# A change to a kernel

A Trainium2 kernel in raw Bass. Each change is traced through the code before it is run; then its result is given, and at the end why.

## The inputs

From the reference program:

~~~python
D_MODEL = 1024
BATCH = 1
SEQ = 1024
DEPTH = 1
N_MIXERS = 2
N_HGRN = (DEPTH + N_MIXERS - 1) // N_MIXERS
N_CONV = DEPTH // N_MIXERS
HGRN_EXPAND = 128
HGRN_HEADS = D_MODEL // HGRN_EXPAND
HGRN_DK = HGRN_EXPAND
HGRN_FDIM = HGRN_HEADS * HGRN_DK
HGRN_DV = D_MODEL // HGRN_HEADS
HGRN_CHUNK = 64
CONV_WIDTH = 31
FFN_CONV_WIDTH = 3
D_FF = 2816
N_MOD = 6
EPS = 1e-6
kernel_name = "hybrid_hgrn2_conformer_convffn_adaln"
_drawn_inputs = setup_inputs
def setup_inputs(seed: int = 0) -> dict:
    key = jax.random.key(seed)
    ks = jax.random.split(key, 24)
    D, F = D_MODEL, D_FF
    nrm = lambda k, shape, s: jax.random.normal(k, shape, jnp.float32) * s
    return {
        "x": nrm(ks[0], (BATCH, SEQ, D), 1.0),
        "c": nrm(ks[1], (BATCH, D), 1.0),
        "ada_w": nrm(ks[2], (DEPTH, D, N_MOD * D), 0.5 * D ** -0.5),
        "ada_b": nrm(ks[3], (DEPTH, N_MOD * D), 0.02),
        "pre_mix_g": 1.0 + nrm(ks[4], (DEPTH, D), 0.02),
        "post_mix_g": 1.0 + nrm(ks[5], (DEPTH, D), 0.02),
        "pre_ffn_g": 1.0 + nrm(ks[6], (DEPTH, D), 0.02),
        "post_ffn_g": 1.0 + nrm(ks[7], (DEPTH, D), 0.02),
        "hgrn_w_in": nrm(ks[8], (N_HGRN, D, 2 * HGRN_FDIM + 2 * D), D ** -0.5),
        "hgrn_lb_logits": nrm(ks[9], (DEPTH + 1, HGRN_FDIM), 1.0),
        "hgrn_gnorm_g": 1.0 + nrm(ks[10], (N_HGRN, HGRN_DV), 0.02),
        "hgrn_w_out": nrm(ks[11], (N_HGRN, D, D), D ** -0.5),
        "conv_w_in": nrm(ks[12], (N_CONV, D, 2 * D), D ** -0.5),
        "conv_b_in": nrm(ks[13], (N_CONV, 2 * D), 0.02),
        "conv_dw_w": nrm(ks[14], (N_CONV, CONV_WIDTH, D), CONV_WIDTH ** -0.5),
        "conv_dw_b": nrm(ks[15], (N_CONV, D), 0.02),
        "conv_ln_g": 1.0 + nrm(ks[16], (N_CONV, D), 0.02),
        "conv_ln_b": nrm(ks[17], (N_CONV, D), 0.02),
        "conv_w_out": nrm(ks[18], (N_CONV, D, D), D ** -0.5),
        "conv_b_out": nrm(ks[19], (N_CONV, D), 0.02),
        "ffn_w_up": nrm(ks[20], (DEPTH, D, 2 * F), D ** -0.5),
        "ffn_dw_w": nrm(ks[21], (DEPTH, FFN_CONV_WIDTH, 2 * F), FFN_CONV_WIDTH ** -0.5),
        "ffn_dw_b": nrm(ks[22], (DEPTH, 2 * F), 0.02),
        "ffn_w_down": nrm(ks[23], (DEPTH, F, D), F ** -0.5),
    }
def setup_inputs(seed=0):
    import zlib
    import numpy as np
    out = dict(_drawn_inputs(seed))
    spreads = {}
    factors = {'pre_mix_g': 7.453,
     'post_mix_g': 8.0,
     'pre_ffn_g': 20.739,
     'post_ffn_g': 34.09,
     'hgrn_gnorm_g': 8.0,
     'ffn_dw_b': 21.505}
    for name, (base, spread) in spreads.items():
        noise = np.random.default_rng([zlib.crc32(name.encode()), seed]).standard_normal(out[name].shape)
        drawn = base * np.exp(spread * noise) if base else spread * noise
        out[name] = __import__('jax').numpy.asarray(drawn.astype(out[name].dtype))
    for name, factor in factors.items():
        out[name] = (out[name] * factor).astype(out[name].dtype)
    return out
~~~

## The kernel

This version passes the check below. Parts that the changes do not touch are left out, as marked.

~~~python
from contextlib import ExitStack
import concourse.bass as bass
from concourse import mybir
ALU = mybir.AluOpType
ACT = mybir.ActivationFunctionType
F32 = mybir.dt.float32
F32R = mybir.dt.float32r
I32 = mybir.dt.int32
AX_X = mybir.AxisListType.X
P = 128
EPS = 1e-6
BANK = 512
class Tally:
    def __init__(self):
        self.base, self.n = 0, 0
# ... lines 16 to 19 left out
    def now(self):
        return self.base + self.n
    def restart(self, base):
        self.base, self.n = base, 0
def hybrid_layer(nc, x, c, ada_w, ada_b, pre_mix_g, post_mix_g, pre_ffn_g, post_ffn_g,
                 w_in, lb_logits, gnorm_g, w_out, w_up, dw_w, dw_b, w_down, out):
    T, D = x.shape[1], x.shape[2]
    NT = T // P
    KD = D // P
    H = KD
    F = w_down.shape[1]
    FT = F // P
    TH = T // BANK
    LEVELS = 7
    AC = BANK
    JH = KD // 2
    START_PIECES = 2 * D // AC
    PIECES = 6 * D // AC - START_PIECES
    CP = AC // P
    assert T == 1024 and D == 1024 and FT * P == F and NT == 8 and TH == 2 and PIECES == H
    x_rows = x.rearrange("b (n p) d -> (b n) p d", p=P)
    out_rows = out.rearrange("b (n p) d -> (b n) p d", p=P)
# ... lines 42 to 45 left out
    w_down_rows = w_down.rearrange("l (k p) n -> (l k) p n", p=P)
    Q_COL, F_COL, I_COL, G_COL = 0, D, 2 * D, 3 * D
    x1_rows = nc.dram_tensor("x_after_mixer", (NT, P, D), F32, kind="Internal").ap()
    ctx = ExitStack()
    with ctx:
        def sb(name, shape, dt=F32, where=None):
            return (where or ctx).enter_context(nc.sbuf_tensor(name, shape, dt))
        def sem(name):
            return ctx.enter_context(nc.semaphore(name))
# ... lines 55 to 57 left out
        minus_half = sb("minus_half", [P, 8])
# ... lines 59 to 68 left out
        tiny = sb("tiny", [P, 8, 8])
        stat = sb("stat", [P, 8, 8])
        mod_rows = sb("mod_rows", [P, 4, D])
# ... lines 72 to 99 left out
        START_COLS = [v * D + r * AC for r in range(2) for v in range(2)]
# ... lines 101 to 105 left out
        h_f32 = [q_dec[:, 0:BANK], q_dec[:, BANK:T],
# ... lines 107 to 109 left out
        slabs = sb("slabs", [P, 3, D], F32, project)
        WO_EARLY = 5
        wo_early = sb("wo_early", [P, WO_EARLY, 2, D], F32R, project)
        o_split = sb("o_split", [P, 2, 2, KD // 2, P], F32R, project)
        wo_late = sb("wo_late", [P, KD - WO_EARLY, 2, D], F32R, project)
        norm_tile = slabs[:, 0, :]
        def wo_split(k, part):
            return wo_early[:, k, part, :] if k < WO_EARLY else wo_late[:, k - WO_EARLY, part, :]
        project.close()
        mixer.close()
        up = ExitStack()
        up_split = sb("up_split", [P, 2, 2, KD, P], F32R, up)
        up_raw = sb("up_raw", [P, 2, KD, P], F32, up)
        act = sb("act", [P, FT, T], F32, up)
        conv_a, conv_b, sig_a = mod_rows[:, 0, :], mod_rows[:, 1, :], mod_rows[:, 2, :]
        up.close()
        early.close()
        down = ExitStack()
# ... lines 128 to 137 stand in the diff
        UNITS = [(r * (KD // 2) + n, half) for r in range(2) for half in range(2) for n in range(KD // 2)]
        UNIT_BANK = [4, 5, 6, 2, 3] + [4 + u % 3 for u in range(NT + KD - 5)]
        UNIT_BEFORE = [max([v for v in range(u) if UNIT_BANK[v] == UNIT_BANK[u]], default=None)
                       for u in range(NT + KD)]
        vec_in = sem("vec_in")
        dw_in = sem("dw_in")
        x_in = [sem(f"x_in{i}") for i in range(NT)]
        w_in_arrived = [sem(f"w_in_arrived{s}") for s in range(2)]
        start_in = [sem(f"start_in{m}") for m in range(2 * START_PIECES)]
        ada_in = [sem(f"ada_in{s}") for s in range(2)]
        post_in = sem("post_in")
        wo_in = [sem(f"wo_in{s}") for s in range(2)]
        xt_in = [sem(f"xt_in{u}") for u in range(2)]
# ... lines 151 to 158 stand in the diff
        dve_own = sem("dve_own")
        vecs_turned = sem("vecs_turned")
        dw_turned = sem("dw_turned")
        vecs_copied = sem("vecs_copied")
        lb_shifted = sem("lb_shifted")
        lb_exp = sem("lb_exp")
        c_sig = sem("c_sig")
        x_squared = sem("x_squared")
        x_mean = sem("x_mean")
        x_normed = sem("x_normed")
        x_turned = sem("x_turned")
        h_scaled = sem("h_scaled")
        h_split = sem("h_split")
        cond_made = sem("cond_made")
        start_summed = sem("start_summed")
        start_rowed = sem("start_rowed")
        start_copied = sem("start_copied")
        start_turned = sem("start_turned")
# ... lines 177 to 213 left out
        x1_mean = sem("x1_mean")
        x1_normed = sem("x1_normed")
        x1_turned = sem("x1_turned")
        h2_scaled = sem("h2_scaled")
        h2_split = sem("h2_split")
        up_hi = [sem(f"up_hi{s}") for s in range(2)]
        up_lo = [sem(f"up_lo{s}") for s in range(2)]
        upped = [sem(f"upped{s}") for s in range(2)]
        tap0 = [sem(f"tap0{s}") for s in range(2)]
        conved = [sem(f"conved{s}") for s in range(2)]
        a_sig = sem("a_sig")
        gated = sem("gated")
        a_hi = sem("a_hi")
        a_lo = sem("a_lo")
        wd_hi = sem("wd_hi")
        wd_lo = sem("wd_lo")
        downed = sem("downed")
# ... lines 231 to 236 stand in the diff
        block = ctx.enter_context(nc.Block())
        @block.sync
        def _(sp):
            for i, rows in enumerate((c, pre_mix_g, pre_ffn_g)):
                sp.dma_start(vec_rows[i * KD:(i + 1) * KD, :],
                             rows.rearrange("a (k p) -> (a k) p", p=P)).then_inc(vec_in, 16)
            sp.dma_start(vec_rows[3 * KD:5 * KD, :],
                         lb_logits.rearrange("a (k p) -> (a k) p", p=P)).then_inc(vec_in, 16)
            sp.dma_start(vec_rows[5 * KD:7 * KD, :],
                         ada_b[:, 0:2 * D].rearrange("a (k p) -> (a k) p", p=P)).then_inc(vec_in, 16)
            sp.dma_start(vec_rows[7 * KD:VR, :], gnorm_g).then_inc(vec_in, 16)
            sp.dma_start(dw_rows[:, 0:3, :], dw_w.rearrange("a t (n p) -> n (a t) p", p=P)).then_inc(dw_in, 16)
            sp.dma_start(dw_rows[:, 3, :], dw_b.rearrange("a (n p) -> (a n) p", p=P)).then_inc(dw_in, 16)
            def load_w(n, col):
                sp.dma_start(w_raw[:, n % 2, :, :], w_in_cols[:, :, col]).then_inc(w_in_arrived[n % 2], 16)
            def load_piece(p):
                for s in range(2):
# ... lines 254 to 280 left out
            with sp.Fori(0, H - 1) as h:
# ... lines 282 to 292 left out
            for k in range(KD):
# ... lines 294 to 296 left out
                if k == 1:
                    sp.dma_start(slabs[:, 0, :], post_mix_g.broadcast_to((P, D))).then_inc(post_in, 16)
                if k == 3:
                    sp.wait_ge(mods_made, 1)
                    sp.dma_start(slabs[:, 0, :], post_ffn_g.broadcast_to((P, D))).then_inc(post_in, 16)
            sp.wait_ge(wo_lo, KD)
            sp.dma_start(slabs[:, 1, :], x_rows[0]).then_inc(xt_in[0], 16)
            sp.dma_start(slabs[:, 2, :], x_rows[1]).then_inc(xt_in[1], 16)
            with sp.Fori(0, NT // 2 - 1) as ii:
                for u in range(2):
                    sp.wait_ge(x1_made, 2 * ii + u + 1)
                    sp.dma_start(x1_rows[2 * ii + u], mod_rows[:, 1 + u, :]).then_inc(x1_stored[u], 16)
                    sp.dma_start(slabs[:, 1 + u, :], x_rows[2 * ii + u + 2]).then_inc(xt_in[u], 16)
            sp.wait_ge(o_lo[1], NT)
            sp.dma_start(up_raw[:, 0, :, :], w_up_cols[:, :, 0:P]).then_inc(up_in[0], 16)
            sp.dma_start(up_raw[:, 1, :, :], w_up_cols[:, :, F:F + P]).then_inc(up_in[1], 16)
            for u in range(2):
                sp.wait_ge(x1_made, NT - 1 + u)
                sp.dma_start(x1_rows[NT - 2 + u], mod_rows[:, 1 + u, :]).then_inc(x1_stored[u], 16)
            with sp.Fori(0, FT - 1) as j:
                for s in range(2):
                    sp.wait_ge(up_lo[s], j + 1)
                    sp.dma_start(up_raw[:, s, :, :],
                                 w_up_cols[:, :, bass.ds(s * F + P + j * P, P)]).then_inc(up_in[s], 16)
# ... lines 321 to 329 stand in the diff
                    sp.dma_start(wd_raw[:, s, :], w_down_rows[4 * m + s, :, 0:BANK]).then_inc(wd_in[s], 16)
            for s in range(2):
                sp.wait_ge(wd_lo, FT + s - 5)
                sp.dma_start(wd_raw[:, s, :], w_down_rows[FT - 2 + s, :, 0:BANK]).then_inc(wd_in[s], 16)
# ... lines 334 to 350 stand in the diff
            pool.memset(ident[:, :], 0.0).then_inc(pool_own, own.up())
            pool.memset(level_mask[:, :, :], 1.0).then_inc(pool_own, own.up())
            pool.memset(ones[:, :], 1.0).then_inc(consts_made, 1)
            pool.memset(minus_half[:, :], -0.5).then_inc(consts_made, 1)
            pool.wait_ge(pool_own, own.now)
            pool.affine_select(out=ident[:, :], in_=ident[:, :], compare_op=ALU.not_equal, fill=1.0, base=0,
                               pattern=[[-1, P]], channel_multiplier=1).then_inc(consts_made, 1)
            for j in range(LEVELS):
                half = 1 << j
                m = level_mask[:, j, :].rearrange("p (n w) -> p n w", w=half)
                blocks = P // (2 * half)
                pool.affine_select(out=m, in_=m, compare_op=ALU.is_ge, fill=0.0, base=0,
                                   pattern=[[-2 * half, blocks], [0, half]],
                                   channel_multiplier=1).then_inc(pool_own, own.up())
                pool.wait_ge(pool_own, own.now)
                pool.affine_select(out=m, in_=m, compare_op=ALU.is_ge, fill=0.0, base=half - 1,
                                   pattern=[[2 * half, blocks], [0, half]],
                                   channel_multiplier=-1).then_inc(consts_made, 1)
            pool.memset(scores[:, :], 0.0).then_inc(consts_made, 1)
            pool.wait_ge(consts_made, 2)
            for r in range(2):
                some = slice(r * (NT // 2), (r + 1) * (NT // 2))
                pool.wait_ge(x_mean, r + 1)
                pool.tensor_tensor(stat[:, 0, some], tiny[:, 0, some], minus_half[:, 0:NT // 2],
                                   ALU.pow).then_inc(rooted, 1)
            with pool.Fori(0, H) as h:
                pool.wait_ge(o_mean, h + 1)
                pool.tensor_tensor(stat[:, 1, :], tiny[:, 1, :], minus_half[:, :], ALU.pow).then_inc(rooted, 1)
            with pool.Fori(0, NT) as i:
                pool.wait_ge(y_mean, i + 1)
                pool.tensor_tensor(stat[:, 2, 0:1], tiny[:, 2, 0:1], minus_half[:, 0:1],
                                   ALU.pow).then_inc(rooted, 1)
# ... lines 383 to 391 stand in the diff
            for i in range(NT):
                sa.wait_ge(x_in[i], 16)
                if i > 0:
                    sa.wait_ge(x_squared, i)
                sa.activation(pair(0), x_sb[:, i, :], ACT.Square,
                              accum_out=tiny[:, 5, i:i + 1]).then_inc(x_squared, 1)
                if i == 1:
                    sa.wait_ge(lb_shifted, 1)
                    sa.activation(stat[:, 5:7, :], stat[:, 5:7, :], ACT.Exp).then_inc(lb_exp, 1)
                    sa.activation(cond[:, :], vec_cols[:, 0:KD], ACT.Sigmoid).then_inc(c_sig, 1)
            def split_w(n, s, load):
                sa.wait_ge(w_in_arrived[s], 16 * load)
                if not isinstance(n, int) or n >= 2:
                    sa.wait_ge(projected, n - 1)
                sa.activation(w_split[:, s, 0, :, :], w_raw[:, s, :, :], ACT.Copy).then_inc(w_hi, 1)
            def ada_row(p, dst):
                sa.wait_ge(ada_spread, p + 1)
                sa.activation(mod_flat[:, bass.ts(dst, AC)], ps[:, 6, :], ACT.Copy).then_inc(ada_rowed, 1)
            def copy_start(p):
                sa.wait_ge(start_rowed, p + 1)
                sa.activation(start_row, ps[0:1, 7, :], ACT.Copy).then_inc(start_copied, 1)
# ... lines 413 to 415 left out
            for u, (k, half) in enumerate(UNITS):
# ... lines 417 to 421 left out
                for dst in (h_f32[u % 4], hT[:, 0, k, 0:BANK])[:2 - half]:
                    last = sa.activation(dst, ps[:, UNIT_BANK[u], :], ACT.Identity, bias=mix_shift[:, k:k + 1],
# ... lines 424 to 452 left out
            def head_square(h):
                sa.wait_ge(o_ready, h + 1)
                sa.activation(tok[:, :, :].rearrange("p n d -> p (n d)"), pair(3), ACT.Square).then_inc(o_squared, 1)
            sigmoid_f(0)
            split_w(2, 0, 2)
            with sa.Fori(0, H - 1) as h:
# ... lines 459 to 489 left out
            def square_y(i, u):
                sa.wait_ge(o_used[1], i + 1)
                sa.activation(pair(3), pair(u), ACT.Square, accum_out=tiny[:, 6, 0:1]).then_inc(y_squared, 1)
# ... lines 493 to 498 left out
            def norm_x1(i, u):
                sa.wait_ge(x1_made, i + 1)
                sa.activation(pair(3), mod_rows[:, 1 + u, :], ACT.Square,
                              accum_out=tiny[:, 7, 0:1]).then_inc(x1_squared, 1)
# ... lines 503 to 505 left out
                sa.activation(norm_tile, mod_rows[:, 1 + u, :], ACT.Copy,
                              scale=stat[:, 3, 0:1]).then_inc(x1_normed, 1)
# ... lines 508 to 526 left out
            with sa.Fori(1, NT // 2 - 1) as ii:
# ... lines 528 to 552 left out
            for u in range(2):
                sa.wait_ge(x1_stored[u], 16 * NT // 2)
            first_tap(0, 0, conv_a)
            split_up(1, 0)
            sigmoid_a(0)
            first_tap(0, 1, conv_b)
            split_up(1, 1)
            with sa.Fori(1, FT - 1) as j:
                first_tap(j, 0, conv_a)
                split_up(j + 1, 0)
                sigmoid_a(j)
                first_tap(j, 1, conv_b)
                split_up(j + 1, 1)
            first_tap(FT - 1, 0, conv_a)
            sigmoid_a(FT - 1)
            def split_down(kk, k, r, load, freed=lambda kk: kk - 1):
                s = r % 2
                if freed:
                    sa.wait_ge(downed, freed(kk))
                sa.activation(a_split[:, s, 0, :], act[:, k, :], ACT.Copy).then_inc(a_hi, 1)
                sa.wait_ge(wd_in[r], 16 * load)
# ... lines 574 to 580 stand in the diff
            split_down(0, 0, 0, 1, None)
            split_down(1, 1, 1, 1, None)
            first_tap(FT - 1, 1, conv_b)
            split_down(2, 2, 2, 1)
            split_down(3, 3, 3, 1)
            with sa.Fori(1, FT // 4) as m:
                for r in range(4):
                    split_down(4 * m + r, 4 * m + r, r, m + 1)
            sa.wait_ge(gated, FT)
            split_down(FT - 2, FT - 2, 0, FT // 4 + 1)
            split_down(FT - 1, FT - 1, 1, FT // 4 + 1)
            split_down(FT, 0, 2, FT // 4 + 1)
            for t in range(NT):
                square_out(0, t)
            split_down(FT + 1, 1, 3, FT // 4 + 1, None)
            with sa.Fori(0, FT // 4) as m:
                for r in range(4):
# ... lines 598 to 605 stand in the diff
            own = Tally()
            def link(ins):
                ins.then_inc(dve_own, own.up())
                ve.wait_ge(dve_own, own.now)
            ve.wait_ge(vecs_turned, 1)
            ve.tensor_copy(vec_cols[:, :], ps[:, 4, 0:VR]).then_inc(vecs_copied, 1)
            ve.wait_ge(vecs_copied, 1)
            l0, l1 = vec_cols[:, 3 * KD:4 * KD], vec_cols[:, 4 * KD:5 * KD]
            e0, e1 = stat[:, 5, :], stat[:, 6, :]
            link(ve.tensor_tensor(stat[:, 7, :], l0, l1, ALU.max))
            ve.tensor_tensor(e0, l0, stat[:, 7, :], ALU.subtract)
            ve.tensor_tensor(e1, l1, stat[:, 7, :], ALU.subtract).then_inc(lb_shifted, 1)
            ve.wait_ge(dw_turned, 1)
            ve.tensor_copy(dw_cols[:, :, :].rearrange("p t n -> p (t n)"), ps[:, 5, 0:8 * FT]).then_inc(vecs_copied, 1)
            ve.wait_ge(lb_exp, 1)
            link(ve.tensor_tensor(stat[:, 7, :], e0, e1, ALU.add))
            link(ve.reciprocal(stat[:, 7, :], stat[:, 7, :]))
            link(ve.tensor_tensor(low[:, :], e0, stat[:, 7, :], ALU.mult))
            ve.tensor_scalar(high[:, :], low[:, :], -1.0, 1.0, ALU.mult, ALU.add)
            ve.wait_ge(c_sig, 1)
            ve.tensor_tensor(cond[:, :], cond[:, :], vec_cols[:, 0:KD], ALU.mult).then_inc(cond_made, 1)
            ve.wait_ge(cond_made, 1)
            for r in range(2):
                some = slice(r * (NT // 2), (r + 1) * (NT // 2))
                ve.wait_ge(x_squared, (r + 1) * (NT // 2))
                ve.tensor_scalar(tiny[:, 0, some], tiny[:, 5, some], 1.0 / D, EPS,
                                 ALU.mult, ALU.add).then_inc(x_mean, 1)
                ve.wait_ge(rooted, r + 1)
                for i in range(r * (NT // 2), (r + 1) * (NT // 2)):
                    ve.tensor_scalar(x_sb[:, i, :], x_sb[:, i, :], stat[:, 0, i:i + 1], None,
                                     ALU.mult).then_inc(x_normed, 1)
# ... lines 637 to 640 left out
            def ada_piece(p):
                acc = ada_acc[:, :]
                for s in range(2):
                    ve.wait_ge(ada_in[s], 16 * (s + 1) * (p + 1))
                    for j in range(JH):
                        k = s * JH + j
                        if k == 0:
                            if not isinstance(p, int) or p > 0:
                                ve.wait_ge(ada_spread, p)
                            ins = ve.tensor_scalar(acc, ada_raw[:, s, j, :], cond[:, k:k + 1], None, ALU.mult)
                        else:
                            ins = ve.scalar_tensor_tensor(out=acc, in0=ada_raw[:, s, j, :], scalar=cond[:, k:k + 1],
                                                          in1=acc, op0=ALU.mult, op1=ALU.add)
                        if j == JH - 1:
                            ins.then_inc(ada_used, 1)
                            ve.wait_ge(ada_used, 2 * p + s + 1)
                        else:
                            link(ins)
                ve.tensor_tensor(ada_acc[0:1, :], ada_acc[0:1, :], ada_bias[:, :], ALU.add).then_inc(ada_summed, 1)
            def start_piece(p):
# ... lines 661 to 664 left out
                for j in range(JH):
                    src = ada_slot[2 * p % len(ada_slot)][:, j, :]
                    if j == 0:
                        ins = ve.tensor_scalar(acc, src, cond[:, j:j + 1], None, ALU.mult)
                    else:
                        ins = ve.scalar_tensor_tensor(out=acc, in0=src, scalar=cond[:, j:j + 1],
                                                      in1=acc, op0=ALU.mult, op1=ALU.add)
                    if j < JH - 1:
                        link(ins)
                ins.then_inc(start_summed, 1)
            def start_mod(p):
# ... lines 676 to 679 left out
                if p % 2 == 0:
                    ve.tensor_tensor(mix_shift[:, some], ps[:, 7, 0:CP], bias, ALU.add).then_inc(mix_made, 1)
                else:
                    link(ve.scalar_tensor_tensor(out=mix_scale[:, some], in0=ps[:, 7, 0:CP], scalar=1.0, in1=bias,
                                                 op0=ALU.add, op1=ALU.add))
                    ve.tensor_tensor(mix_scale[:, some], mix_scale[:, some],
                                     vec_cols[:, KD:2 * KD][:, some], ALU.mult).then_inc(mix_made, 1)
            def modulation(shift, scale, gain):
                ve.tensor_copy(shift[:, :], ps[:, 7, 0:KD])
                return ve.scalar_tensor_tensor(out=scale[:, :], in0=ps[:, 7, KD:2 * KD], scalar=1.0, in1=gain,
                                               op0=ALU.add, op1=ALU.mult)
            def split_units(first, end):
                for u in range(first, end):
                    k, half = UNITS[u]
                    hi, lo = (hT[:, part, k, half * BANK:(half + 1) * BANK] for part in range(2))
                    ve.wait_ge(h_scaled, u + 1)
                    if half == 1:
                        link(ve.tensor_copy(hi, h_f32[u % 4]))
# ... lines 698 to 711 left out
            def forget(h):
                ve.wait_ge(sig_done, 3 * h + 1)
                ve.tensor_scalar(f_dec[:, :], gate[:, :], high[:, bass.ds(h, 1)], low[:, bass.ds(h, 1)],
                                 ALU.mult, ALU.add).then_inc(sig_used, 1)
            def mask(n, bank_n):
# ... lines 717 to 722 left out
                ve.copy_predicated(
                    scores[:, :].rearrange("p (n two w) -> p n two w", two=2, w=half)[:, :, 1, :],
                    level_mask[:, n - 1, :].bitcast(I32).unsqueeze(1).broadcast_to((P, NT, P // 2)),
                    ps[:, bank_n, :].rearrange("p (n w) -> p n w", w=half)).then_inc(masked, 1)
# ... lines 727 to 730 left out
            def take_level(h, n):
                j = n - 1
                half = 1 << j
                tj = total(j).rearrange("p (n two) -> p n two", two=2)
                blocks = T // (2 * half)
                right = q_dec[:, :].rearrange("p (n two w) -> p n two w", two=2, w=half)[:, :, 1, :]
                left = k_dec[:, :].rearrange("p (n two w) -> p n two w", two=2, w=half)[:, :, 0, :]
# ... lines 738 to 741 left out
                ve.tensor_tensor(total(j + 1).unsqueeze(2), tj[:, :, 0:1], tj[:, :, 1:2], ALU.mult)
# ... lines 743 to 745 left out
                ve.tensor_tensor(right, right, tj[:, :, 0:1].broadcast_to((P, blocks, half)), ALU.mult)
                ve.tensor_tensor(left, left, tj[:, :, 1:2].broadcast_to((P, blocks, half)),
                                 ALU.mult).then_inc(decayed, 1)
                mask(n, level_bank[n])
            level_bank = [None, 6, 7, 4, 5, 4, 5, 4]
            def head_start(h):
                ve.wait_ge(sig_used, 3 * h + 1)
                ve.tensor_scalar(k_dec[:, :], f_dec[:, :], -1.0, 1.0, ALU.mult, ALU.add)
                ve.wait_ge(sig_done, 3 * h + 2)
                ve.tensor_tensor(q_act[:, :], pair(1), gate[:, :], ALU.mult).then_inc(sig_used, 1)
                ve.wait_ge(sig_used, 3 * h + 2)
                ve.tensor_tensor(q_dec[:, :], q_act[:, :], f_dec[:, :], ALU.mult).then_inc(decayed, 1)
# ... lines 758 to 760 left out
            def gate_out(h):
                ve.wait_ge(sig_done, 3 * h + 3)
                ve.tensor_tensor(g_act[:, :], pair(1), gate[:, :], ALU.mult).then_inc(sig_used, 1)
            def head_states(h):
# ... lines 765 to 767 left out
                link(ve.tensor_copy(states[:, 0, :], kv[:, 0, :]))
                for ch in range(1, NT - 1):
                    ins = ve.scalar_tensor_tensor(out=states[:, ch, :], in0=states[:, ch - 1, :],
                                                  scalar=tot[:, ch:ch + 1], in1=kv[:, ch, :],
                                                  op0=ALU.mult, op1=ALU.add)
                    if ch < NT - 2:
                        link(ins)
                ins.then_inc(states_ready, 1)
            def head_norm(h):
                o = pair(3).rearrange("p (c d) -> p c d", d=P)
                ve.wait_ge(o_squared, h + 1)
                link(ve.reduce_sum(tiny[:, 2, :], tok[:, :, :], axis=AX_X))
                ve.tensor_scalar(tiny[:, 1, :], tiny[:, 2, :], 1.0 / P, EPS, ALU.mult, ALU.add).then_inc(o_mean, 1)
                ve.wait_ge(rooted, h + 3)
                ve.tensor_tensor(tok[:, :, :], o, stat[:, 1, :].unsqueeze(2).broadcast_to((P, NT, P)),
                                 ALU.mult).then_inc(o_normed, 1)
            def head_end(h):
                ve.wait_ge(o_turned, h + 1)
# ... lines 786 to 794 stand in the diff
                head_start(h)
                split_w(4 * h + 4, 0)
                for n in range(3, LEVELS + 1):
                    take_level(h, n)
                gate_out(h)
                split_w(4 * h + 5, 1)
                head_states(h)
                forget(h + 1)
                head_norm(h)
                split_w(4 * h + 6, 0)
                head_end(h)
                ve.wait_ge(ada_summed, h + 1)
                ada_piece(h + 1)
                assert own.n == per
            own.restart(base + (H - 1) * per)
            last = H - 1
            def split_wo(k):
                ve.wait_ge(wo_hi, k + 1)
# ... lines 813 to 820 left out
            for n in range(3, LEVELS + 1):
# ... lines 822 to 824 left out
                if n == 5:
                    ve.wait_ge(post_in, 16)
                    ve.tensor_tensor(mod_rows[:, 0, :], mod_rows[:, 0, :], slabs[:, 0, :],
                                     ALU.mult).then_inc(mods_made, 1)
# ... lines 829 to 841 left out
            ve.tensor_tensor(mod_rows[:, 3, :], mod_rows[:, 3, :], slabs[:, 0, :], ALU.mult).then_inc(mods_made, 1)
            head_end(last)
            def make_x1(i, u, times):
                x1 = mod_rows[:, 1 + u, :]
                ve.wait_ge(y_squared, i + 1)
                ve.tensor_scalar(tiny[:, 2, 0:1], tiny[:, 6, 0:1], 1.0 / D, EPS,
                                 ALU.mult, ALU.add).then_inc(y_mean, 1)
                if not isinstance(times, int) or times > 0:
                    ve.wait_ge(x1_stored[u], 16 * times)
                ve.wait_ge(rooted, 2 + H + 2 * i + 1)
                link(ve.scalar_tensor_tensor(out=x1, in0=pair(u), scalar=stat[:, 2, 0:1], in1=mod_rows[:, 0, :],
                                             op0=ALU.mult, op1=ALU.mult))
                ve.wait_ge(xt_in[u], 16 * (times + 1))
                ve.tensor_tensor(x1, x1, slabs[:, 1 + u, :], ALU.add).then_inc(x1_made, 1)
            def mean_x1(i):
                ve.wait_ge(x1_squared, i + 1)
                ve.tensor_scalar(tiny[:, 3, 0:1], tiny[:, 7, 0:1], 1.0 / D, EPS,
                                 ALU.mult, ALU.add).then_inc(x1_mean, 1)
            def split_h2(i):
# ... lines 861 to 863 left out
                link(ve.tensor_copy(hi, h2))
# ... lines 865 to 880 left out
            base, per = own.now, 4
            with ve.Fori(1, NT // 2 - 1) as ii:
                own.restart(base + (ii - 1) * per)
# ... lines 884 to 886 left out
            own.restart(base + (NT // 2 - 2) * per)
# ... lines 888 to 898 left out
            def more_taps(j, s, dst):
                ft = j + s * FT
                ve.wait_ge(tap0[s], j + 1)
                link(ve.scalar_tensor_tensor(out=dst[:, 1:T], in0=pair(s)[:, 0:T - 1],
                                             scalar=dw_cols[:, 1, bass.ds(ft, 1)], in1=dst[:, 1:T],
                                             op0=ALU.mult, op1=ALU.add))
                ve.scalar_tensor_tensor(out=dst[:, 2:T], in0=pair(s)[:, 0:T - 2],
                                        scalar=dw_cols[:, 0, bass.ds(ft, 1)], in1=dst[:, 2:T],
                                        op0=ALU.mult, op1=ALU.add).then_inc(conved[s], 1)
            def gate_ffn(j):
                ve.wait_ge(conved[1], j + 1)
                link(ve.tensor_tensor(conv_b, conv_b, conv_a, ALU.mult))
                ve.wait_ge(a_sig, j + 1)
                ve.tensor_tensor(act[:, j, :], conv_b, sig_a, ALU.mult).then_inc(gated, 1)
            base, per = own.now, 3
            with ve.Fori(0, FT - 1) as j:
                own.restart(base + j * per)
# ... lines 916 to 921 left out
            own.restart(base + (FT - 1) * per)
            more_taps(FT - 1, 0, conv_a)
            def split_down(kk, k, r):
                s = r % 2
                ve.wait_ge(a_hi, kk + 1)
                ve.tensor_tensor(a_split[:, s, 1, :], act[:, k, :], a_split[:, s, 0, :].bitcast(F32),
                                 ALU.subtract).then_inc(a_lo, 1)
                ve.wait_ge(wd_hi, kk + 1)
                ve.tensor_tensor(wd_split[:, s, 1, :], wd_raw[:, r, :], wd_split[:, s, 0, :].bitcast(F32),
                                 ALU.subtract).then_inc(wd_lo, 1)
            split_down(0, 0, 0)
            split_down(1, 1, 1)
            more_taps(FT - 1, 1, conv_b)
            gate_ffn(FT - 1)
            split_down(2, 2, 2)
            split_down(3, 3, 3)
            with ve.Fori(1, FT // 4) as m:
                for r in range(4):
                    split_down(4 * m + r, 4 * m + r, r)
            split_down(FT - 2, FT - 2, 0)
            split_down(FT - 1, FT - 1, 1)
            split_down(FT, 0, 2)
# ... lines 944 to 971 stand in the diff
            PARTS = ((HI, HI), (HI, LO), (LO, HI))
            def turn(dst, src, n=P):
                return pe.transpose(dst, src, ident[0:n, 0:n])
            pe.wait_ge(consts_made, 3 + LEVELS + 1)
            pe.wait_ge(vec_in, 16 * 6)
            turn(ps[:, 4, 0:VR], vec_rows, VR).then_inc(vecs_turned, 1)
            pe.wait_ge(dw_in, 32)
            for t in range(4):
                last = turn(ps[:, 5, 2 * FT * t:2 * FT * (t + 1)], dw_rows[:, t, :], 2 * FT)
            last.then_inc(dw_turned, 1)
            def spread(p):
                pe.wait_ge(ada_summed, p + 1)
                if not isinstance(p, int) or p > 0:
                    pe.wait_ge(ada_rowed, p)
                pe.matmul(ps[:, 6, :], ones[:, :], ada_acc[:, :], start=True, stop=True).then_inc(ada_spread, 1)
            def turn_mods(row):
                for v in range(2):
                    for k in range(KD):
                        last = turn(ps[:, 7, v * KD + k:v * KD + k + 1],
                                    mod_rows[0:1, row + v, k * P:(k + 1) * P], 1)
                last.then_inc(mod_turned, 1)
            def project_tile(s, half, k):
                for n, (a, b) in enumerate(PARTS):
                    last = pe.matmul(ps[:, 2 * s + half, :], w_split[:, s, a, k, :],
                                     hT[:, b, k, half * BANK:(half + 1) * BANK],
# ... lines 997 to 1016 left out
            def level(h, n, bank_n, masked_n=None):
# ... lines 1018 to 1021 left out
                for ch in range(NT):
                    moving = chunk(q_dec, ch).rearrange("p (n two w) -> p n two w", two=2, w=half)[:, :, 1, :]
                    last = pe.matmul(ps[:, bank_n, ch * (P // 2):(ch + 1) * (P // 2)], chunk(k_dec, ch), moving,
# ... lines 1025 to 1059 left out
            def turn_unit(u):
# ... lines 1061 to 1064 left out
                for n in range(NT // 2):
                    last = turn(ps[:, UNIT_BANK[u], n * P:(n + 1) * P],
                                x_sb[:, half * (NT // 2) + n, k * P:(k + 1) * P])
                last.then_inc(x_turned, 1)
            def start_piece(p):
                m = 2 * p + 1
                row = ps[0:1, 7, :]
# ... lines 1072 to 1079 left out
            def turn_start(p):
                pe.wait_ge(start_copied, p + 1)
                for tile in range(CP):
                    last = turn(ps[:, 7, tile:tile + 1], start_row[:, tile * P:(tile + 1) * P], 1)
# ... lines 1084 to 1096 left out
            pe.matmul(ps[:, 7, :], ones[:, :], x_sb[:, 0, 0:BANK], start=True, stop=True)
# ... lines 1098 to 1149 left out
            with pe.Fori(0, H - 1) as h:
# ... lines 1151 to 1174 left out
            def mix_out(i, u, q, first=False):
                pe.wait_ge(o_lo[q], i + 1)
                for kq in range(KD // 2):
# ... lines 1178 to 1180 left out
                    for half in range(2):
                        for n, (a, b) in enumerate(PARTS):
                            last = pe.matmul(ps[:, 2 * u + half, :], o_split[:, q, a, kq, :],
                                             wo_split(k, b)[:, half * BANK:(half + 1) * BANK],
# ... lines 1185 to 1197 left out
            with pe.Fori(0, NT // 2 - 1) as ii:
# ... lines 1199 to 1204 left out
            def up_half(s, half, done=None):
                for k in range(KD):
                    for n, (a, b) in enumerate(PARTS):
                        last = pe.matmul(ps[:, 2 * s + half, :], up_split[:, s, a, k, :],
                                         hT[:, b, k, half * BANK:(half + 1) * BANK],
# ... lines 1210 to 1223 left out
            with pe.Fori(1, FT) as j:
# ... lines 1225 to 1229 left out
            def down_tile(s, t, start, stop):
                for n, (a, b) in enumerate(PARTS):
                    last = pe.matmul(ps[:, t, :], a_split[:, s, a, t * P:(t + 1) * P], wd_split[:, s, b, :],
                                     start=(start and n == 0), stop=(stop and n == 2))
                return last
            def down_step(kk, s):
                pe.wait_ge(wd_lo, kk + 1)
                for t in range(NT):
                    last = down_tile(s, t, False, False)
                last.then_inc(downed, 1)
            def down_half(half):
                base = half * FT
                pe.wait_ge(wd_lo, base + 1)
                for t in range(NT):
                    if half == 1:
                        pe.wait_ge(left_kept, t + 1)
                    elif t in (0, 2):
                        pe.wait_ge(conved[t // 2], FT)
                    last = down_tile(0, t, True, False)
                last.then_inc(downed, 1)
                down_step(base + 1, 1)
# ... lines 1251 to 1261 stand in the diff
_INS = ["x", "c", "ada_w", "ada_b", "pre_mix_g", "post_mix_g", "pre_ffn_g", "post_ffn_g", "hgrn_w_in",
        "hgrn_lb_logits", "hgrn_gnorm_g", "hgrn_w_out", "ffn_w_up", "ffn_dw_w", "ffn_dw_b", "ffn_w_down"]
def kernel(**inputs):
    import numpy as _np
    import concourse.bacc as _bacc
    from concourse import mybir as _mybir
    from concourse.bass_utils import run_bass_kernel_spmd as _run
    nc = _bacc.Bacc("TRN2", target_bir_lowering=False, num_devices=1)
    arrays, args = {}, []
    for name in _INS:
        a = _np.ascontiguousarray(inputs[name])
        arrays[f"in_{name}"] = a
        args.append(nc.dram_tensor(f"in_{name}", a.shape, _mybir.dt.from_np(a.dtype), kind="ExternalInput").ap())
    shape = arrays["in_x"].shape
    args.append(nc.dram_tensor("out_x", shape, _mybir.dt.from_np(_np.dtype("float32")), kind="ExternalOutput").ap())
    hybrid_layer(nc, *args)
    r = _run(nc, [arrays], core_ids=[0])
    return r.results[0]["out_x"]
~~~

## The check

Each version is built for the chip and then run in the instruction-level simulator with its race detector on. The run must end, and the outputs must be finite and agree with the reference within bounds. A version can fail by a data race, a semaphore race, a deadlock, NaN or inf, wrong values, a read of memory that it has not written, or a refusal by the build. The simulator fills memory that was never written with NaN and refuses most reads of bytes that still belong to an earlier tile.

## Change 1, to the kernel above

~~~diff
--- before.py
+++ after.py
@@ -128,10 +128,10 @@
         a_split = sb("a_split", [P, 2, 2, T], F32R, down)
         wd_split = sb("wd_split", [P, 2, 2, BANK], F32R, down)
         wd_raw = sb("wd_raw", [P, 4, BANK], F32, down)
-        y_left = sb("y_left", [P, NT, BANK], F32, down)
-        x1_in = sb("x1_in", [P, 2, D], F32, down)
-        out_sb = sb("out_sb", [P, 2, D], F32, down)
+        y_gained = sb("y_gained", [P, NT, D], F32, down)
         down.close()
+        out_sb = act[:, 0:NT, :]
+        squares = act[:, NT:NT + NT // 2, :].rearrange("p n (two d) -> p (n two) d", two=2)
         ps = ctx.enter_context(nc.psum_tensor("ps", [P, 8, BANK], F32))
         def pair(n):
             return ps[:, 2 * n:2 * n + 2, :].rearrange("p a b -> p (a b)")
@@ -151,8 +151,8 @@
         x1_stored = [sem(f"x1_stored{u}") for u in range(2)]
         up_in = [sem(f"up_in{s}") for s in range(2)]
         wd_in = [sem(f"wd_in{s}") for s in range(4)]
-        x1_back = [sem(f"x1_back{u}") for u in range(2)]
-        out_stored = [sem(f"out_stored{u}") for u in range(2)]
+        x1_back = [sem(f"x1_back{t}") for t in range(NT)]
+        out_stored = sem("out_stored")
         pool_own = sem("pool_own")
         consts_made = sem("consts_made")
         rooted = sem("rooted")
@@ -231,6 +231,8 @@
         y_bank = sem("y_bank")
         out_squared = sem("out_squared")
         left_kept = sem("left_kept")
+        right_kept = sem("right_kept")
+        left_mean = sem("left_mean")
         out_mean = sem("out_mean")
         out_rooted = sem("out_rooted")
         out_made = sem("out_made")
@@ -321,9 +323,6 @@
             sp.wait_ge(upped[1], FT)
             for kk in range(4):
                 sp.dma_start(wd_raw[:, kk, :], w_down_rows[kk, :, 0:BANK]).then_inc(wd_in[kk], 16)
-            for u in range(2):
-                sp.wait_ge(x1_stored[u], 16 * NT // 2)
-                sp.dma_start(x1_in[:, u, :], x1_rows[u]).then_inc(x1_back[u], 16)
             with sp.Fori(1, FT // 4) as m:
                 for s in range(4):
                     sp.wait_ge(wd_lo, 4 * m + s - 3)
@@ -334,17 +333,24 @@
             for s in range(2):
                 sp.wait_ge(wd_lo, FT + s - 3)
                 sp.dma_start(wd_raw[:, 2 + s, :], w_down_rows[s, :, BANK:D]).then_inc(wd_in[2 + s], 16)
-            with sp.Fori(0, FT // 4) as m:
+            def load_right(m, s):
+                sp.wait_ge(wd_lo, FT + 4 * m + s - 1)
+                sp.dma_start(wd_raw[:, s, :], w_down_rows[4 * m + s + 2, :, BANK:D]).then_inc(wd_in[s], 16)
+            with sp.Fori(0, FT // 4 - 2) as m:
                 for s in range(4):
-                    sp.wait_ge(wd_lo, FT + 4 * m + s - 1)
-                    sp.dma_start(wd_raw[:, s, :], w_down_rows[4 * m + s + 2, :, BANK:D]).then_inc(wd_in[s], 16)
+                    load_right(m, s)
+            for u in range(2):
+                sp.wait_ge(x1_stored[u], 16 * NT // 2)
+            for m in range(2):
+                for s in range(4):
+                    load_right(FT // 4 - 2 + m, s)
+                    t = 4 * m + s
+                    sp.wait_ge(a_lo, FT + t + 1)
+                    sp.dma_start(out_sb[:, t, :], x1_rows[t]).then_inc(x1_back[t], 16)
             for t in range(NT):
                 sp.wait_ge(out_made, t + 1)
-                sp.dma_start(out_rows[t], out_sb[:, t % 2, :]).then_inc(out_stored[t % 2], 16)
-                if t + 2 < NT:
-                    sp.dma_start(x1_in[:, t % 2, :], x1_rows[t + 2]).then_inc(x1_back[t % 2], 16)
-            for u in range(2):
-                sp.wait_ge(out_stored[u], 16 * NT // 2)
+                sp.dma_start(out_rows[t], out_sb[:, t, :]).then_inc(out_stored, 16)
+            sp.wait_ge(out_stored, 16 * NT)
         @block.gpsimd
         def _(pool):
             own = Tally()
@@ -383,9 +389,9 @@
                 pool.wait_ge(x1_mean, i + 1)
                 pool.tensor_tensor(stat[:, 3, 0:1], tiny[:, 3, 0:1], minus_half[:, 0:1],
                                    ALU.pow).then_inc(rooted, 1)
-            for t in range(0, NT, 2):
-                pool.wait_ge(out_mean, t // 2 + 1)
-                pool.tensor_tensor(stat[:, 4, t:t + 2], tiny[:, 4, t:t + 2], minus_half[:, 0:2],
+            for t in range(NT):
+                pool.wait_ge(out_mean, t + 1)
+                pool.tensor_tensor(stat[:, 4, t:t + 1], tiny[:, 4, t:t + 1], minus_half[:, 0:1],
                                    ALU.pow).then_inc(out_rooted, 1)
         @block.scalar
         def _(sa):
@@ -574,7 +580,7 @@
                 sa.activation(wd_split[:, s, 0, :], wd_raw[:, r, :], ACT.Copy).then_inc(wd_hi, 1)
             def square_out(half, t):
                 sa.wait_ge(y_bank, half * NT + t + 1)
-                sa.activation(y_left[:, t, :] if half == 0 else out_sb[:, t % 2, 0:BANK], ps[:, t, :], ACT.Square,
+                sa.activation(y_gained[:, t, 0:BANK] if half == 0 else squares[:, t, :], ps[:, t, :], ACT.Square,
                               accum_out=tiny[:, half, t:t + 1]).then_inc(out_squared, 1)
             sa.wait_ge(upped[1], FT)
             sa.wait_ge(gated, 2)
@@ -598,8 +604,6 @@
                     split_down(FT + 2 + 4 * m + r, 4 * m + r + 2, r, m + (FT // 4 + 2),
                                lambda kk: kk - 2)
             for t in range(NT):
-                if t >= 2:
-                    sa.wait_ge(out_stored[t % 2], 16 * (t // 2))
                 square_out(1, t)
         @block.vector
         def _(ve):
@@ -786,9 +790,9 @@
                 ve.wait_ge(sig_used, 3 * h + 3)
                 ve.scalar_tensor_tensor(out=oT[:, h, :], in0=pair(2), scalar=vec_cols[:, 7 * KD:VR],
                                         in1=g_act[:, :], op0=ALU.mult, op1=ALU.mult).then_inc(head_out, 1)
+            ada_piece(0)
             forget(0)
             split_w(2, 0)
-            ada_piece(0)
             base, per = own.now, (NT - 2) + 1 + 2 * (JH - 1)
             with ve.Fori(0, H - 1) as h:
                 own.restart(base + h * per)
@@ -944,28 +948,28 @@
             g2 = mod_rows[:, 3, :]
             for t in range(NT):
                 ve.wait_ge(out_squared, t + 1)
-                ve.tensor_tensor(y_left[:, t, :], ps[:, t, :], g2[:, 0:BANK], ALU.mult).then_inc(left_kept, 1)
+                ve.tensor_tensor(y_gained[:, t, 0:BANK], ps[:, t, :], g2[:, 0:BANK], ALU.mult).then_inc(left_kept, 1)
             split_down(FT + 1, 1, 3)
+            ve.tensor_scalar(tiny[:, 5, :], tiny[:, 0, :], 1.0 / D, EPS, ALU.mult, ALU.add).then_inc(left_mean, 1)
             with ve.Fori(0, FT // 4) as m:
                 for r in range(4):
                     split_down(FT + 2 + 4 * m + r, 4 * m + r + 2, r)
             def finish(t):
-                o, x1 = out_sb[:, t % 2, :], x1_in[:, t % 2, :]
-                ve.wait_ge(out_rooted, t // 2 + 1)
-                ve.wait_ge(x1_back[t % 2], 16 * (t // 2 + 1))
-                ve.scalar_tensor_tensor(out=o[:, 0:BANK], in0=y_left[:, t, :], scalar=stat[:, 4, t:t + 1],
-                                        in1=x1[:, 0:BANK], op0=ALU.mult, op1=ALU.add)
-                ve.scalar_tensor_tensor(out=o[:, BANK:D], in0=o[:, BANK:D], scalar=stat[:, 4, t:t + 1],
-                                        in1=x1[:, BANK:D], op0=ALU.mult, op1=ALU.add).then_inc(out_made, 1)
-            for t in range(0, NT, 2):
-                for u in range(2):
-                    ve.wait_ge(out_squared, NT + t + u + 1)
-                    ve.tensor_tensor(out_sb[:, u, BANK:D], ps[:, t + u, :], g2[:, BANK:D], ALU.mult)
-                link(ve.tensor_tensor(tiny[:, 5, t:t + 2], tiny[:, 0, t:t + 2], tiny[:, 1, t:t + 2], ALU.add))
-                ve.tensor_scalar(tiny[:, 4, t:t + 2], tiny[:, 5, t:t + 2], 1.0 / D, EPS,
-                                 ALU.mult, ALU.add).then_inc(out_mean, 1)
-                for u in range(2):
-                    finish(t + u)
+                ve.wait_ge(right_kept, t + 1)
+                ve.wait_ge(out_rooted, t + 1)
+                ve.wait_ge(x1_back[t], 16)
+                ve.scalar_tensor_tensor(out=out_sb[:, t, :], in0=y_gained[:, t, :], scalar=stat[:, 4, t:t + 1],
+                                        in1=out_sb[:, t, :], op0=ALU.mult, op1=ALU.add).then_inc(out_made, 1)
+            ve.wait_ge(left_mean, 1)
+            for t in range(NT):
+                ve.wait_ge(y_bank, NT + t + 1)
+                ve.tensor_tensor(y_gained[:, t, BANK:D], ps[:, t, :], g2[:, BANK:D], ALU.mult).then_inc(right_kept, 1)
+                ve.wait_ge(out_squared, NT + t + 1)
+                ve.scalar_tensor_tensor(out=tiny[:, 4, t:t + 1], in0=tiny[:, 1, t:t + 1], scalar=1.0 / D,
+                                        in1=tiny[:, 5, t:t + 1], op0=ALU.mult, op1=ALU.add).then_inc(out_mean, 1)
+                if t > 0:
+                    finish(t - 1)
+            finish(NT - 1)
         @block.tensor
         def _(pe):
             HI, LO = 0, 1
@@ -1251,11 +1255,12 @@
                 with pe.Fori(1, FT // 2 - 1) as kk:
                     for s in range(2):
                         down_step(base + 2 * kk + s, s)
+                if half == 0:
+                    down_step(base + FT - 2, 0)
                 pe.wait_ge(wd_lo, base + FT)
                 for t in range(NT):
-                    last = down_tile(0, t, False, False)
-                    if t == NT - 1:
-                        last.then_inc(downed, 1)
+                    if half == 1:
+                        down_tile(0, t, False, False)
                     down_tile(1, t, False, True).then_inc(y_bank, 1)
             down_half(0)
             down_half(1)
~~~

### Trace

1. The hunks in order.
 - Buffers: `y_left`, `x1_in` and the old `out_sb` go. `y_gained` [P,8,1024] comes, `out_sb` becomes `act[:, 0:8, :]` and `squares` a view of `act[:, 8:12, :]`.
 - Semaphores: eight `x1_back`, one `out_stored`, new `right_kept` and `left_mean`.
 - Sync: early x1 loads removed, `load_right` split 3 + 2, x1 loads interleaved in the last 2, stores rewritten.
 - Pool: the root is taken per column t.
 - Scalar: `square_out` targets change and the `out_stored` wait goes.
 - Vector: `ada_piece(0)` moves before `forget(0)`; left mean, right product and `finish` are rewritten.
 - Tensor: in half 0, step FT-2 becomes a `down_step`; in half 1 the tail has no `downed` increment.

2. Space. Removed per partition: 8\*512\*4 = 16 KiB, plus 8, plus 8 = 32 KiB. Added: 8\*1024\*4 = 32 KiB. The `down` stack keeps its extent, and `act` gets aliases only. `squares` is [P,4,1024] regrouped to [P,8,512], which matches a bank of 512. Semaphores grow by 6 - 1 + 2 = 7 against a chip total of 256; the whole count cannot be formed from the printed lines.

3. Does `downed` still cover its waits? FT = 22. Half 0 gives 1 + 1 + 18 (kk = 1..9, two each, steps 2..19) + 1 for step 20 = 21. Half 1 gives 1 + 1 + 18 = 20, total 41. Scalar waits `downed` >= kk-1 in the first half: kk = 22 needs 21, which is the end of step 20, the last reader of slot 0. For kk = 24 the wait is 22, meaning step 22 is done. The last, kk = 43, needs 41, meaning step 41 is done, and 41 is reached. No count is short. kk = 23 has no such wait, but it follows `square_out(0, 7)`, which waits `y_bank` 8, after the last read of slot 1.

4. Are all K tiles accumulated? Half 0: 0, 1, 2..19, then 20 by `down_step(base + FT - 2, 0)` with wait `wd_lo` 21, then 21 by `down_tile(1, t, False, True)` after `wd_lo` 22. Half 1 does 20 and 21 per t after `wd_lo` 44. Each tile is used once and the sums are complete.

5. `act` reuse by x1. Could a DMA overwrite `act[:, t, :]` before its second-half read? Sync waits `a_lo` >= FT + t + 1; for t = 0 that is 23, the increment of the Vector split for kk = 22 that read act 0, and for t = 7 it is 30. Vector itself waited `a_hi` kk+1, so the Scalar copy is done too. Both readers are covered. The waits cannot block: `load_right(3, 0)` already waited `wd_lo` 33, and the weight loads that feed it have been issued.

6. `load_right` values: m = 3, s = 0 waits 33 and loads row 14; m = 4, s = 3 waits 40 and loads row 21. Slot s was last used by kk = FT+4m+s-2, whose `wd_lo` is that wait. `x1_stored[u]` >= 64 is the full total of four stores, so the DRAM rows have landed before they are read back.

7. `squares`: `square_out(1, t)` writes act 8..11 after `y_bank` 9 + t. The PE gave that only after `wd_lo` 44, and the Vector reads of act come earlier on the in-order Vector queue. Closed. `out_sb[:, t, :]` does not touch rows 8..11.

8. `ada_piece(0)` moved. It waits `ada_in` 16 and 32 and its own links. The sync lines that issue that load, and what they wait on, are left out, so nothing about a cycle follows. `per` counts only loop bodies, and `base` is taken after both placements.

9. Statistics. `tiny[:, 5, :]` is made after Vector waited `out_squared` 8, so tiny 0 is whole; `left_mean` is waited. For t, `tiny[:, 4, t]` = tiny1/D + (tiny0/D + EPS), after `out_squared` 9 + t. Pool waits `out_mean` t+1, and `finish` waits `out_rooted` t+1. The arithmetic is that of the old code, regrouped.

10. `finish(t)` reads both halves of `y_gained`. The right half is guarded by `right_kept` t+1, and the left product is earlier on the same FIFO queue. x1 arrives under `x1_back[t]` 16. The store follows `out_made` t+1, and the final wait is 128 = 8\*16, with no intermediate wait on the shared semaphore. Operands are SBUF fp32 of [P,1024], legal for Vector.

11. PSUM at the tail. The removed lines had `ve.wait_ge(out_squared, NT + t + u + 1)` in front of `ve.tensor_tensor(out_sb[:, u, BANK:D], ps[:, t + u, :], ...)`. The new lines are `ve.wait_ge(y_bank, NT + t + 1)`, then `ve.tensor_tensor(y_gained[:, t, BANK:D], ps[:, t, :], ...)`; the `out_squared` wait stands only after that product. Scalar has `sa.wait_ge(y_bank, half * NT + t + 1)`, then an ACTIVATE Square of `ps[:, t, :]`. Are the two bank reads ordered by anything else?

12. Trip t = 0: the PE raises `y_bank` to 9 and both engines pass the same wait, then both read all 128 partitions of bank 0. Scalar's earlier work ended with the split of kk = 43, and Vector's with its `wd_lo` 44, which had to precede `y_bank` 9. Both queues are therefore free and both reads start together. Trip t = 4: both wait for 13 and read bank 4; Vector first waited `out_squared` 12, which covers Scalar's Squares only through bank 3. Trip t = 7: both wait for 16, bank 7, the same shape. Nothing orders Scalar's read of bank t against Vector's.

13. Both accesses are reads, so no bytes are disputed. Is it harmless? The Trainium skill's PSUM page states that two different engines on one bank and one 32-partition quadrant at once collide, a ScalarE read with a VectorE read included, with a hardware error and mostly wrong data to the readers. Elsewhere the printed kernel keeps the pair apart: `make_x1` waits `y_squared`, `head_norm` waits `o_squared`, and the left loop waits `out_squared`. Here the separating wait is gone.

14. PE against these reads: in half 1, bank t is not written after its `y_bank` increment, and half 0 is protected by `left_kept` t+1. Neither adds another conflict.

15. Weighing. Counts, buffer reuse and arithmetic hold. The one fault found is the unordered Scalar and Vector access to the same PSUM bank in the second half, first at bank 0, with both engines released by the same increment. The remaining doubt is whether the detector counts two reads as a bank conflict. The forecast is a PSUM bank conflict.

Verdict before the run: it fails with a data race (chance of passing: 27 in 100).

### Result

The version failed with a data race.

~~~text
PsumBankConflict: PSUM bank conflict (core 0): Activation READ(ps) and the earlier DVE READ(ps) both use PSUM bank 0, partitions 0-31, and nothing orders them: the earlier instruction is DVE instruction #880 and engine Activation is only synchronized with DVE instructions through #879.
Prior Instruction I-2070 : DVE TensorTensor wait:S[y_bank]>=9 out=[dt.float32@y_gained_set+512:[[8192, 128], [1, 512]]] in=[dt.float32@ps_set:[[4096, 128], [1, 512]], dt.float32@mod_rows_set+3584:[[4096, 128], [1, 512]]] op=AluOpType.mult  update:S[right_kept]++1
Current Instruction I-1125 : ACT Activation wait:S[y_bank]>=9 out=[dt.float32@act_set+8192:[[22528, 128], [1, 512]], dt.float32@tiny_set+8:[[64, 128], [1, 1]]] in=[dt.float32@ps_set:[[4096, 128], [1, 512]], 0, 1, 0] func=ActivationFunctionType.Square  update:S[out_squared]++1
~~~

## Trying a fix

Step 12 found it at t = 0: I-2070 is Vector's product, I-1125 Scalar's Square into `act` row 8 and `tiny[:, 1, 0]`. Both wait `y_bank` 9; Activation knows DVE only through #879, not #880. Taking `out_squared` before the product orders every bank and restores the removed wait.

~~~diff
--- before.py
+++ after.py
@@ -963,7 +963,6 @@
             ve.wait_ge(left_mean, 1)
             for t in range(NT):
-                ve.wait_ge(y_bank, NT + t + 1)
+                ve.wait_ge(out_squared, NT + t + 1)
                 ve.tensor_tensor(y_gained[:, t, BANK:D], ps[:, t, :], g2[:, BANK:D], ALU.mult).then_inc(right_kept, 1)
-                ve.wait_ge(out_squared, NT + t + 1)
                 ve.scalar_tensor_tensor(out=tiny[:, 4, t:t + 1], in0=tiny[:, 1, t:t + 1], scalar=1.0 / D,
                                         in1=tiny[:, 5, t:t + 1], op0=ALU.mult, op1=ALU.add).then_inc(out_mean, 1)
~~~

`out_squared` reaches NT + t + 1 only after Scalar's Square of bank t, which itself waited `y_bank` for that bank, so the product follows both the PE write and Scalar's read. Scalar waits on nothing that Vector makes in this tail, so no cycle arises. No count or space changes. A later fault in the x1 loads or `finish` could have been hidden, but their waits trace as complete. A pass is likely. Chance of passing: 90 in 100.

The patched version passed the check.

The run confirms that the new order closes the bank conflict and that no second fault shows in the check; the patched version was not run on a chip. The patch cures the fault. It gives up the product's release on `y_bank`, so the product of bank t can no longer come before Scalar's Square of that bank; the rest of the change stays. Hunks such as the moved `ada_piece(0)` passed only together with the others.

## Why change 1 failed

The deciding rule is in the Trainium skill's PSUM page: two engines may not access one bank and quadrant at once, reads against reads included. The original kernel kept it by having Vector wait on `out_squared` before its product. That page gives measured collisions on trn2, with status 1004 and mostly wrong data for the readers, so a chip is exposed whenever the reads overlap. This kernel on a chip: not run.

The trace in hindsight. Steps 11 and 12 decided it: the `out_squared` wait had left its place in front of the product, and both engines pass on the same `y_bank` count. The recounts hold: `downed` reaches 21 and then 41, the last weight load waits for 40, and `y_gained` adds the 32 KiB that the removed buffers free. The result settles the doubt in step 15: the detector does count two reads as a bank conflict. The patched version keeps the rest of the change, so it supports the closings on buffer reuse and counts, and shows that the semaphore total left open in step 2 fits. Step 8 left its question open because of left-out sync lines, and that moved call passed too. Step 2 is wrong in one detail: 256 semaphores is the count of one NeuronCore, not of the chip.

To carry over. When a change moves or removes a wait between two engines' uses of one PSUM bank in the same 32-partition quadrant, check that some wait still orders the two accesses, even if both only read; a shared wait on the matmul's semaphore releases them together.
